# One shared slot pool for raw and split weights, deeper split-ahead in the expert phase, and a two-step hidden-activation split

A Trainium2 kernel in Tile, reviewed for correctness before it was run.

## The reference

~~~python
import jax, jax.numpy as jnp
from jax import lax
import numpy as np
D_MODEL = 1024
BATCH = 1
SEQ = 256
DEPTH = 2
CHUNK = 64
MEM_LEN = 256
HEAD_GROUP = 64
A_WIDTH = 384
B_WIDTH = 320
C_WIDTH = 320
MIX_WIDTH = A_WIDTH + B_WIDTH + C_WIDTH
N_MIX_GROUPS = MIX_WIDTH // HEAD_GROUP
C_GROUPS = C_WIDTH // HEAD_GROUP
A_KERNEL = 31
B_KERNEL = 3
GMLP_BLOCK = 128
PROJ_WIDTH = 2 * A_WIDTH + 3 * B_WIDTH + 2 * C_WIDTH
X_HEADS = 4
X_HEAD_DIM = D_MODEL // X_HEADS
D_FF = 2816
N_EXPERTS = 8
TOP_K = 2
D_EXPERT = 3584
N_DENSE = (DEPTH + 1) // 2
N_MOE = DEPTH // 2
EPS = 1e-6
kernel_name = "hybrid_conv_gmlp_moe_encoder"
def rmsnorm(x, g):
    xf = x.astype(jnp.float32)
    y = xf * lax.rsqrt(jnp.mean(xf * xf, axis=-1, keepdims=True) + EPS)
    return (y * g.astype(jnp.float32)).astype(x.dtype)
def layernorm(x, g, b):
    xf = x.astype(jnp.float32)
    mu = jnp.mean(xf, axis=-1, keepdims=True)
    xc = xf - mu
    var = jnp.mean(xc * xc, axis=-1, keepdims=True)
    y = xc * lax.rsqrt(var + EPS) * g.astype(jnp.float32) + b.astype(jnp.float32)
    return y.astype(x.dtype)
def causal_depthwise_conv(x, w):
    k, c = w.shape
    return lax.conv_general_dilated(
        x, w[:, None, :], window_strides=(1,), padding=[(k - 1, 0)],
        dimension_numbers=("NWC", "WIO", "NWC"), feature_group_count=c)
def chunk_spatial_gate(u, v, ws, bias):
    bsz, s, c = v.shape
    n_blocks = s // GMLP_BLOCK
    chunk_id = jnp.arange(GMLP_BLOCK) // CHUNK
    mask = chunk_id[:, None] >= chunk_id[None, :]
    ws = jnp.where(mask[None], ws, jnp.zeros((), ws.dtype))
    vb = v.reshape(bsz, n_blocks, GMLP_BLOCK, C_GROUPS, HEAD_GROUP)
    mixed = jnp.einsum("gij,bnjgc->bnigc", ws, vb) + bias.T[None, None, :, :, None]
    return u * mixed.reshape(bsz, s, c)
def hybrid_mixer(xn, w_in, conv_a_w, conv_a_b, ln_a_g, ln_a_b, conv_b_w,
                 ln_c_g, ln_c_b, gmlp_ws, gmlp_b, mix_out_g, w_mix_out):
    z = xn @ w_in
    splits = [A_WIDTH, 2 * A_WIDTH, 2 * A_WIDTH + B_WIDTH,
              2 * A_WIDTH + 2 * B_WIDTH, 2 * A_WIDTH + 3 * B_WIDTH]
    a_val, a_gate, b_gate, c_gate, b_in, c_z = jnp.split(z, splits, axis=-1)
    ya = a_val * jax.nn.sigmoid(a_gate)
    ya = causal_depthwise_conv(ya, conv_a_w) + conv_a_b
    ya = jax.nn.silu(layernorm(ya, ln_a_g, ln_a_b))
    yb = b_gate * causal_depthwise_conv(c_gate * b_in, conv_b_w)
    c_z = jax.nn.gelu(c_z)
    c_u, c_v = jnp.split(c_z, 2, axis=-1)
    c_v = layernorm(c_v, ln_c_g, ln_c_b)
    yc = chunk_spatial_gate(c_u, c_v, gmlp_ws, gmlp_b)
    y = jnp.concatenate([ya, yb, yc], axis=-1)
    bsz, s, _ = y.shape
    y = rmsnorm(y.reshape(bsz, s, N_MIX_GROUPS, HEAD_GROUP),
                mix_out_g.reshape(N_MIX_GROUPS, HEAD_GROUP)).reshape(bsz, s, MIX_WIDTH)
    return y @ w_mix_out
def memory_cross_attention(xn, memn, w_xq, w_xkv, w_xo):
    bsz, s, _ = xn.shape
    m = memn.shape[1]
    q = (xn @ w_xq).reshape(bsz, s, X_HEADS, X_HEAD_DIM)
    k, v = jnp.split(memn @ w_xkv, 2, axis=-1)
    k = k.reshape(bsz, m, X_HEADS, X_HEAD_DIM)
    v = v.reshape(bsz, m, X_HEADS, X_HEAD_DIM)
    scores = jnp.einsum("bshd,bmhd->bhsm", q, k).astype(jnp.float32) * (X_HEAD_DIM ** -0.5)
    p = jax.nn.softmax(scores, axis=-1).astype(v.dtype)
    o = jnp.einsum("bhsm,bmhd->bshd", p, v).reshape(bsz, s, D_MODEL)
    return o @ w_xo
def swiglu(x, w_gate, w_up, w_down):
    return (jax.nn.silu(x @ w_gate) * (x @ w_up)) @ w_down
def moe_swiglu(xn, w_router, w_gate, w_up, w_down):
    bsz, s, d = xn.shape
    xt = xn.reshape(-1, d)
    logits = (xt @ w_router).astype(jnp.float32)
    top_vals, top_idx = lax.top_k(logits, TOP_K)
    top_w = jax.nn.softmax(top_vals, axis=-1)
    combine = jnp.sum(jax.nn.one_hot(top_idx, N_EXPERTS, dtype=jnp.float32) * top_w[..., None], axis=1)
    combine = combine.astype(xn.dtype)
    y = jnp.zeros_like(xt)
    for e in range(N_EXPERTS):
        y = y + combine[:, e:e + 1] * swiglu(xt, w_gate[e], w_up[e], w_down[e])
    return y.reshape(bsz, s, d)
def setup_inputs(seed: int = 0) -> dict:
    key = jax.random.key(seed)
    ks = jax.random.split(key, 32)
    f32 = jnp.float32
    def nrm(k, shape, scale):
        return jax.random.normal(k, shape, f32) * scale
    def gain(k, shape):
        return 1.0 + 0.02 * jax.random.normal(k, shape, f32)
    return {
        "x": nrm(ks[0], (BATCH, SEQ, D_MODEL), 1.0),
        "mem": nrm(ks[1], (BATCH, MEM_LEN, D_MODEL), 1.0),
        "norm_mix_g": gain(ks[2], (DEPTH, D_MODEL)),
        "w_in": nrm(ks[3], (DEPTH, D_MODEL, PROJ_WIDTH), D_MODEL ** -0.5),
        "conv_a_w": nrm(ks[4], (DEPTH, A_KERNEL, A_WIDTH), A_KERNEL ** -0.5),
        "conv_a_b": nrm(ks[5], (DEPTH, A_WIDTH), 0.02),
        "ln_a_g": gain(ks[6], (DEPTH, A_WIDTH)),
        "ln_a_b": nrm(ks[7], (DEPTH, A_WIDTH), 0.02),
        "conv_b_w": nrm(ks[8], (DEPTH, B_KERNEL, B_WIDTH), B_KERNEL ** -0.5),
        "ln_c_g": gain(ks[9], (DEPTH, C_WIDTH)),
        "ln_c_b": nrm(ks[10], (DEPTH, C_WIDTH), 0.02),
        "gmlp_ws": nrm(ks[11], (DEPTH, C_GROUPS, GMLP_BLOCK, GMLP_BLOCK), GMLP_BLOCK ** -0.5),
        "gmlp_b": 1.0 + nrm(ks[12], (DEPTH, C_GROUPS, GMLP_BLOCK), 0.1),
        "mix_out_g": gain(ks[13], (DEPTH, MIX_WIDTH)),
        "w_mix_out": nrm(ks[14], (DEPTH, MIX_WIDTH, D_MODEL), MIX_WIDTH ** -0.5),
        "norm_x_g": gain(ks[15], (DEPTH, D_MODEL)),
        "norm_mem_g": gain(ks[16], (DEPTH, D_MODEL)),
        "w_xq": nrm(ks[17], (DEPTH, D_MODEL, D_MODEL), D_MODEL ** -0.5),
        "w_xkv": nrm(ks[18], (DEPTH, D_MODEL, 2 * D_MODEL), D_MODEL ** -0.5),
        "w_xo": nrm(ks[19], (DEPTH, D_MODEL, D_MODEL), D_MODEL ** -0.5),
        "norm_ffn_g": gain(ks[20], (DEPTH, D_MODEL)),
        "ffn_w_gate": nrm(ks[21], (N_DENSE, D_MODEL, D_FF), D_MODEL ** -0.5),
        "ffn_w_up": nrm(ks[22], (N_DENSE, D_MODEL, D_FF), D_MODEL ** -0.5),
        "ffn_w_down": nrm(ks[23], (N_DENSE, D_FF, D_MODEL), D_FF ** -0.5),
        "moe_router": nrm(ks[24], (N_MOE, D_MODEL, N_EXPERTS), D_MODEL ** -0.5),
        "moe_w_gate": nrm(ks[25], (N_MOE, N_EXPERTS, D_MODEL, D_EXPERT), D_MODEL ** -0.5),
        "moe_w_up": nrm(ks[26], (N_MOE, N_EXPERTS, D_MODEL, D_EXPERT), D_MODEL ** -0.5),
        "moe_w_down": nrm(ks[27], (N_MOE, N_EXPERTS, D_EXPERT, D_MODEL), D_EXPERT ** -0.5),
        "norm_final_g": gain(ks[28], (D_MODEL,)),
    }
def reference(x, mem, norm_mix_g, w_in, conv_a_w, conv_a_b, ln_a_g, ln_a_b, conv_b_w,
              ln_c_g, ln_c_b, gmlp_ws, gmlp_b, mix_out_g, w_mix_out, norm_x_g, norm_mem_g,
              w_xq, w_xkv, w_xo, norm_ffn_g, ffn_w_gate, ffn_w_up, ffn_w_down,
              moe_router, moe_w_gate, moe_w_up, moe_w_down, norm_final_g):
    h = x
    for layer in range(DEPTH):
        h = h + hybrid_mixer(rmsnorm(h, norm_mix_g[layer]), w_in[layer], conv_a_w[layer],
                             conv_a_b[layer], ln_a_g[layer], ln_a_b[layer], conv_b_w[layer],
                             ln_c_g[layer], ln_c_b[layer], gmlp_ws[layer], gmlp_b[layer],
                             mix_out_g[layer], w_mix_out[layer])
        h = h + memory_cross_attention(rmsnorm(h, norm_x_g[layer]), rmsnorm(mem, norm_mem_g[layer]),
                                       w_xq[layer], w_xkv[layer], w_xo[layer])
        hn = rmsnorm(h, norm_ffn_g[layer])
        i = layer // 2
        if layer % 2 == 0:
            h = h + swiglu(hn, ffn_w_gate[i], ffn_w_up[i], ffn_w_down[i])
        else:
            h = h + moe_swiglu(hn, moe_router[i], moe_w_gate[i], moe_w_up[i], moe_w_down[i])
    return rmsnorm(h, norm_final_g)
_drawn_inputs = setup_inputs
def setup_inputs(seed=0):
    import zlib
    import numpy as np
    out = dict(_drawn_inputs(seed))
    spreads = {}
    factors = {'ln_c_g': 3.771,
     'ln_c_b': 3.247,
     'norm_x_g': 8.0,
     'norm_mem_g': 3.846,
     'norm_final_g': 7.483,
     'norm_ffn_g': 3.169}
    for name, (base, spread) in spreads.items():
        noise = np.random.default_rng([zlib.crc32(name.encode()), seed]).standard_normal(out[name].shape)
        drawn = base * np.exp(spread * noise) if base else spread * noise
        out[name] = __import__('jax').numpy.asarray(drawn.astype(out[name].dtype))
    for name, factor in factors.items():
        out[name] = (out[name] * factor).astype(out[name].dtype)
    return out
~~~

## The kernel before

This version passed the check below.

Parts that the change does not touch are left out, as marked.

~~~python
import contextlib
import numpy as np
import concourse.bass as bass
from concourse import mybir
F32 = mybir.dt.float32
F32R = mybir.dt.float32r
BF16 = mybir.dt.bfloat16
I32 = mybir.dt.int32
AF = mybir.ActivationFunctionType
OP = mybir.AluOpType
AX = mybir.AxisListType
SP_ = mybir.EngineType.SP
P = 128
D = 1024
S = 256
NT = S // P
KC = D // P
AW, BW, CW = 384, 320, 320
AK, BK = 31, 3
HEADS = 4
FF = 2816
NE = 8
FE = 3584
EPS = 1e-6
RSQRT_SEED = 1597463007.0
C_MIX, C_X, C_MEM, C_FFN, C_OUT = 0, 8, 16, 24, 32
C_AW, C_AB, C_BW, C_GB = 40, 133, 136, 145
NCC = 150
KORD = [6, 7, 4, 5, 3, 0, 1, 2]
ORDER = ["L 13 s b k a 4 k 5 k m 8 g 11 r k k 41 k 68 k 30 x t k 183 v1000 v8 33",
         "7 b s a k k k 4 m g 23 k k r k 42 k 86 v 31 t 14 v4 66"]
TAPS = [(3, 4, 1), (3, 4, 2)]
SCALE_A = [1, 1]
ATTEND = ["q0 q1 S0 q2 S1 T0 q3 O0 T1 S2 S3 O1.T2.T3.O2.O3.",
          "q0 q1 S0 q2 T0 S1 q3 T1 O0 S2 S3 O1..T2 T3.O2 O3.."]
FULL = ["1111111110001100", "0110001111101100"]
SPL = [(j * 512, min(512, FF - j * 512)) for j in range((FF + 511) // 512)]
KEPT = 2
R_BUFS = 16
M_BUFS = 8
SPLIT_BUFS = 3
SPLIT_AHEAD = 3
HALF = 64
SMALL = 4
LEAD = 3
NJ = FE // 512
SMALL_BUFS = 24
def trunk(tc, x, xt_in, mem, mt_in, wa, wb, wc, wl0, wk1, wl1, wff, wmoe, cc, tk, moec, ident_d, gfin, out):
    nc = tc.nc
    PE, ACT, DVE, POOL = nc.tensor, nc.scalar, nc.vector, nc.gpsimd
    with contextlib.ExitStack() as c:
        c.enter_context(tc.manual_schedule())
        cp = c.enter_context(tc.tile_pool(name="cp", bufs=1))
        rp = c.enter_context(tc.tile_pool(name="rp", bufs=R_BUFS))
        mp = c.enter_context(tc.tile_pool(name="mp", bufs=M_BUFS))
        hp = c.enter_context(tc.tile_pool(name="hp", bufs=SPLIT_BUFS))
        sp = c.enter_context(tc.tile_pool(name="sp", bufs=SMALL_BUFS))
        pp = c.enter_context(tc.tile_pool(name="pp", bufs=8, space=bass.MemoryType.PSUM))
        n_ = [0]
        def nm(s):
            n_[0] += 1
            return f"{s}{n_[0]}"
        def R(shape, dt=F32, s="r"):
            return rp.tile(shape, dt, name=nm(s), tag="r")
        def M(shape, dt=F32, s="m"):
            return mp.tile(shape, dt, name=nm(s), tag="m")
        def T(shape, dt=F32):
            return sp.tile(shape, dt, name=nm("t"), tag="t")
        def mm(s="mm"):
            return pp.tile([P, 512], F32, name=nm(s), tag="mm")
        h = [cp.tile([P, D], F32, name=f"h{t}") for t in range(NT)]
        ident = cp.tile([P, P], F32, name="ident")
        cct = cp.tile([P, 2 * NCC], F32, name="cct")
        warm = sp.tile([P, 1], F32, name="warm", tag="t")
# ... lines 75 to 90 left out
        def pop(n):
            while n and bg:
                q = bg.pop(0)
                q.pop(0)()
# ... lines 95 to 97 left out
        class Stream:
            def __init__(self, srcs, ahead):
                self.src = srcs
                self.parts = [(i, j, w, f) for i, (_, w, full) in enumerate(srcs) for j, f in enumerate(full)]
                self.ahead = ahead
                self.raw, self.split, self.nd, self.ns, self.i = {}, {}, 0, 0, 0
                self.tiles = {}
                self.wide = False
            def dma(self, upto, then=None):
                while self.nd < min(upto, len(self.src)):
                    a, w, full = self.src[self.nd]
                    n = len(full)
                    r = R([P, n * w], s="w")
                    if callable(a):
                        a = a()
                    if self.nd:
                        nc.sync.dma_start(out=r, in_=a)
                    else:
                        for j in range(n):
                            nc.sync.dma_start(out=r[:, j * w:(j + 1) * w], in_=a[:, j * w:(j + 1) * w])
                            if then and j == 0:
                                then()
                    self.raw[self.nd] = r
                    self.nd += 1
            def do_split(self):
                c, j, w, full = self.parts[self.ns]
                self.dma(c + 1)
                if full:
                    self.split[self.ns] = self.raw[c][:, j * w:(j + 1) * w]
                    self.ns += 1
                    self.dma(c + self.ahead)
                    return
                n = len(self.src[c][2])
                if c not in self.tiles:
                    self.tiles = {c: (hp.tile([P, n * w], F32R, name=nm("hi"), tag="hi"),
                                      hp.tile([P, n * w], F32R, name=nm("lo"), tag="lo"))}
                hi, lo = self.tiles[c]
                m = n - j if self.wide else 1
                ws = slice(j * w, (j + m) * w)
                r = self.raw[c][:, ws]
                ACT.activation(hi[:, ws], r, AF.Copy)
                DVE.tensor_tensor(lo[:, ws], r, hi[:, ws].bitcast(F32), op=OP.subtract)
                for i in range(j, j + m):
                    ws = slice(i * w, (i + 1) * w)
                    self.split[self.ns] = hi[:, ws], lo[:, ws]
                    self.ns += 1
                self.dma(c + self.ahead)
            def get(self, held=0):
                i = self.i
                c0 = self.parts[i - held][0]
                while (self.ns < min(i + 1 + SPLIT_AHEAD, len(self.parts))
                       and self.parts[self.ns][0] < c0 + SPLIT_BUFS):
                    self.do_split()
                self.i += 1
                return self.split.pop(i)
            def many(self, n):
                return [self.get(held=j) for j in range(n)]
        def mm3(ps, ah, al, bh, bl, start, stop):
            PE.matmul(ps, ah, bh, start=start, stop=False)
            PE.matmul(ps, ah, bl, start=False, stop=False)
            PE.matmul(ps, al, bh, start=False, stop=stop)
        def tok(t):
            return slice(t * P, (t + 1) * P)
        def rsqrt(v, n):
            y, vh = T([P, n]), T([P, n])
            DVE.tensor_scalar(y.bitcast(I32), v.bitcast(I32), -0.5, RSQRT_SEED, op0=OP.mult, op1=OP.add)
            DVE.tensor_scalar(vh, v, -0.5, None, op0=OP.mult)
            a = T([P, n])
            for _ in range(3):
                pop(1)
# ... lines 168 to 177 left out
        class Rms:
            def __init__(self, src):
                self.src = src
                self.nt = len(src)
                self.ss = T([P, self.nt, 2])
            def sq(self, t, n):
# ... lines 184 to 190 left out
            def all(self):
# ... lines 192 to 194 left out
                return self.r()
        def evict_hl(hi, lo, ps):
            ACT.activation(hi, ps, AF.Copy)
            DVE.tensor_tensor(lo, ps, hi.bitcast(F32), op=OP.subtract)
        def evict_bank(items):
            for hi, lo, ps, g in items:
                ACT.activation(hi, ps, AF.Copy, scale=g)
            for hi, lo, ps, g in items:
                DVE.scalar_tensor_tensor(lo, ps, g, hi.bitcast(F32), op0=OP.mult, op1=OP.subtract)
        class XT:
            def __init__(self, s="xt"):
                self.t = [R([P, 2, 4, S], F32R, s=s) for _ in range(2)]
            def hi(self, k, sl=slice(None)):
                return self.t[k // 4][:, 0, k % 4, sl]
            def lo(self, k, sl=slice(None)):
                return self.t[k // 4][:, 1, k % 4, sl]
        def transpose_in(xt, xs, l, gcol, ks):
            for k0 in range(0, len(ks), 2):
                kk = ks[k0:k0 + 2]
                ps = mm().rearrange("p (k s) -> p k s", k=2)
                for j, k in enumerate(kk):
                    for t in range(NT):
                        PE.transpose(ps[:, j, tok(t)], xs[:, t, k * P:(k + 1) * P], ident)
                evict_bank([(xt.hi(k), xt.lo(k), ps[:, j, :], col(l, gcol + k)) for j, k in enumerate(kk)])
        class Norm:
            def __init__(self, l, gcol, split=True, more=()):
# ... lines 221 to 224 left out
            def T(self, t, k0s=(0, 4)):
                for k0 in k0s:
# ... lines 227 to 231 left out
                    if self.split:
                        evict_bank([(self.xt.hi(k, tok(t)), self.xt.lo(k, tok(t)), p_, g) for k, p_, g in src])
                    else:
                        for k, p_, g in src:
                            if k0:
                                ev = lambda k=k, p_=p_, g=g: DVE.tensor_scalar(
                                    self.xf[:, k, tok(t)], p_, g, None, op0=OP.mult)
                                if t:
# ... lines 240 to 244 left out
            def load(self, raw, k0, k1):
                ks = range(k0, k1)
                gs = [col(self.l, self.g + k) for k in ks]
                for k, g in zip(ks, gs):
                    ACT.activation(self.xt.hi(k), raw[:, k, :], AF.Copy, scale=g)
                for k, g in zip(ks, gs):
                    DVE.scalar_tensor_tensor(self.xt.lo(k), raw[:, k, :], g, self.xt.hi(k).bitcast(F32),
                                             op0=OP.mult, op1=OP.subtract)
            def stats(self):
                self.rms.sq(1, 1)
                self.r = self.rms.r()
        def proj_cm(st, xt, ps):
            wh, wl = st.get()
            for k in range(KC):
                w = slice(k * P, (k + 1) * P)
                mm3(ps, wh[:, w], wl[:, w], xt.hi(k), xt.lo(k), k == 0, k == KC - 1)
        def residual(accs, t, n):
            w = slice(n * 512, (n + 1) * 512)
            DVE.tensor_tensor(h[t][:, w], accs[t][n], h[t][:, w], op=OP.add)
        def out_parts(parts, ks, accs, src, first, last, nxt):
            for t in range(NT):
                for n in range(2):
                    w = slice(n * 512, (n + 1) * 512)
                    for i, k in enumerate(ks):
                        a, b = src(k, t)
                        mm3(accs[t][n], a, b, parts[i][0][:, w], parts[i][1][:, w],
                            first and i == 0, last and i == len(ks) - 1)
                    if last:
                        residual(accs, t, n)
                        if t == 1 and n == 0:
                            nxt.T(0)
                        if (t, n) != (1, 1):
                            nxt.rms.sq(t, n)
        def banks():
            return [[mm("acc") for _ in range(2)] for _ in range(NT)]
        def project_out(st, order, src, nxt, hook):
            accs = banks()
            for i, k in enumerate(order[:-3]):
                hook(i)
                out_parts([st.get()], [k], accs, src, i == 0, False, None)
            hook(KC - 3)
            out_parts(st.many(3), order[-3:], accs, src, False, True, nxt)
        mct = cp.tile([P, 256], F32, name="mct")
        rb = mct[:, 0:S]
# ... lines 289 to 306 left out
        class KV:
# ... lines 308 to 317 left out
            def keep_split(self, c):
                hi, lo = R([P, 2, 1024], F32R, s="khi"), R([P, 2, 1024], F32R, s="klo")
                for j in range(2):
                    ACT.activation(hi[:, j], self.raw[:, j], AF.Copy)
                    DVE.tensor_tensor(lo[:, j], self.raw[:, j], hi[:, j].bitcast(F32), op=OP.subtract)
                    self.kept[2 + 2 * c + j] = hi[:, j], lo[:, j]
            def load(self):
                self.mt = R([P, KC, S], s="mt")
# ... lines 326 to 333 left out
            def k_block(self, st):
# ... lines 335 to 342 left out
                for k in range(KC):
                    ks = slice(k * P, (k + 1) * P)
                    if type(w) is tuple:
                        mm3(self.kps[:, d, :], w[0][:, ks], w[1][:, ks], self.ms.hi(k), self.ms.lo(k),
                            k == 0, k == KC - 1)
                    else:
# ... lines 349 to 352 left out
            def split_m(self, halves=(0, 1)):
                if halves[0] == 0:
                    self.ms = XT("ms")
                for i in halves:
# ... lines 357 to 359 left out
                    DVE.tensor_tensor(t[:, 1], src, t[:, 0].bitcast(F32), op=OP.subtract)
            def v_head(self, st, mid=None):
                hd = self.nv
                self.nv += 1
                if hd % 2 == 0:
                    self.v[hd // 2] = R([P, 2, 2, NT, S], F32R, s="v")
                ps = mm().rearrange("p (t s) -> p t s", t=2)
                parts = st.many(2)
                for t in range(NT):
                    for k in range(KC):
                        p_ = parts[k // 4]
                        w = slice((k % 4) * S, (k % 4 + 1) * S)
                        if type(p_) is tuple:
                            mm3(ps[:, t, :], self.ms.hi(k, tok(t)), self.ms.lo(k, tok(t)),
                                p_[0][:, w], p_[1][:, w], k == 0, k == KC - 1)
                        else:
                            PE.matmul(ps[:, t, :], self.mt[:, k, tok(t)], p_[:, w], start=k == 0, stop=k == KC - 1)
                    if t == 0 and mid:
                        mid()
                v = self.v[hd // 2]
                evict_hl(v[:, 0, hd % 2], v[:, 1, hd % 2], ps)
# ... lines 381 to 384 left out
        def token_group(st, xt, nb, width, per, taps, hooks):
            ps = [[mm("z") for _ in range(nb)] for _ in range(NT)]
            for i in range(KC // per):
                wh, wl = st.get()
                pop(taps)
                for t in range(NT):
                    for b in range(nb):
                        for j in range(per):
                            k = i * per + j
                            w = slice((j * nb + b) * width, (j * nb + b + 1) * width)
                            mm3(ps[t][b][:, 0:width], xt.hi(k, tok(t)), xt.lo(k, tok(t)),
                                wh[:, w], wl[:, w], k == 0, k == KC - 1)
                if i in hooks:
                    hooks[i]()
            return [[b[:, 0:width] for b in row] for row in ps]
        def mixer(l, st, kv, norm, start):
# ... lines 401 to 419 left out
            def tap(dst, src, k, n, wc, bc=None):
                w = col(l, wc + k)[0:n]
                if k:
                    return lambda: DVE.scalar_tensor_tensor(dst, src[:, k:k + S], w, dst, op0=OP.mult, op1=OP.add)
                if bc is None:
                    return lambda: ACT.activation(dst, src[:, 0:S], AF.Copy, scale=w)
                return lambda: ACT.activation(dst, src[:, 0:S], AF.Identity, scale=w, bias=col(l, bc)[0:n])
            def a_block(i, hooks):
                z = token_group(st, xt, 1, 2 * P, 4, TAPS[l][0], hooks)
# ... lines 429 to 475 left out
            def ln(dst, src, g, b, on_dve):
# ... lines 477 to 496 left out
                return stats, affine
            def group_rms(c0, n, on_act):
                ng = n // 64
                ss = T([P, NT * ng])
# ... lines 501 to 673 left out
        class Step:
            ahead = before = mid = nxt = half = done = None
        def up(st, s, accs, mid=None):
            np_ = s.w // 128
            per = 1024 // s.w
# ... lines 679 to 684 left out
            if mid:
                parts = st.many(np_)
                for t in range(NT):
                    for i in range(np_):
                        part(i, *parts[i], t)
                        if t == 0 and i == np_ // 2 - 1:
                            mid()
            else:
                for i in range(np_):
# ... lines 694 to 696 left out
        def act_T(s):
            s.ah, s.al = [], []
            both = R([P, NT, 2, 512], F32R, s="ah")
            for t in range(NT):
# ... lines 701 to 706 left out
                s.al.append(al)
        def down(st, s, hook=None):
            nf = s.w // P
            if s.first:
# ... lines 711 to 718 left out
            for f in range(nf):
                wh, wl = st.get()
                for t in range(NT):
                    for n in range(2):
                        w = slice(n * 512, (n + 1) * 512)
                        mm3(accs[t][n], *src(f, t), wh[:, w], wl[:, w], s.first and f == 0, False)
                if f == nf // 2 - 1 and hook:
                    hook()
        def swiglu(st, steps):
            prev = None
            for s in steps:
                if s.before:
                    s.before()
                g = [mm() for _ in range(NT)]
                up(st, s, g, s.mid)
                s.a = []
                for t in range(NT):
                    a = M([P, 512], s="a")
                    ACT.activation(a[:, 0:s.w], g[t][:, 0:s.w], AF.Silu, scale=s.r(t))
                    s.a.append(a)
                if prev:
                    act_T(prev)
                u = [mm() for _ in range(NT)]
                up(st, s, u)
                for t in range(NT):
                    a, b = s.a[t][:, 0:s.w], u[t][:, 0:s.w]
                    DVE.scalar_tensor_tensor(a, b, s.r(t), a, op0=OP.mult, op1=OP.mult)
                if prev:
                    down(st, prev, None if s is not steps[-1] else lambda: act_T(s))
                prev = s
            down(st, prev)
        def dense_ffn(st, norm, nxt, before):
            box = {}
            steps = []
            def first_mid():
                norm.T(1)
                table(AF.Silu)
                norm.stats()
            for i, (c0, w) in enumerate(SPL):
                s = Step()
                s.w, s.box = w, box
                s.x = lambda k, t: (norm.xt.hi(k, tok(t)), norm.xt.lo(k, tok(t)))
                s.r = lambda t: norm.r[:, t:t + 1]
                s.first, s.last = i == 0, i == len(SPL) - 1
                if i == 0:
                    s.mid = first_mid
                s.before = before.get(i)
                if s.last:
                    s.nxt = nxt
                steps.append(s)
            swiglu(st, steps)
        iota = mct[:, 128:256]
        twice = cp.tile([P, HALF], F32, name="twice")
        tri = cp.tile([P, 2, P], BF16, name="tri")
# ... lines 773 to 779 left out
        def route(norm):
# ... lines 781 to 817 left out
            slot = cp.tile([P, NT, NE], F32, name="slot")
            DVE.scalar_tensor_tensor(slot, pos, 1.0, sel, op0=OP.add, op1=OP.mult)
            comb = cp.tile([P, NT, NE], F32, name="comb")
            nmax = cp.tile([P, 1], I32, name="nmax")
            a, dm, ex, w1, w2 = T([P, NT, NE]), T([P, NT, 1]), T([P, NT]), T([P, NT]), T([P, NT])
            slotp = cp.tile([P, NT, NE], F32, name="slotp")
            combp = cp.tile([P, NT, NE], F32, name="combp")
            which = cp.tile([P, NE], I32, name="which")
            bases = cp.tile([P, NE], F32, name="bases")
            no = NE - 1
            sel7 = cp.tile([P, no, no], F32, name="sel7")
# ... lines 829 to 913 left out
        class Place:
            def __init__(self, run, i, small):
                self.run, self.i, self.small = run, i, small
                self.n = HALF if small else P
            def gather(self):
                i, n = self.i, self.n
# ... lines 920 to 942 left out
                def back():
# ... lines 944 to 947 left out
                    ACT.activation(self.scat, ps[:, 0:S], AF.Copy)
                return [one_hot] + [lambda k=k: block(k) for k in range(0, KC, 512 // n)] + [back]
            def prepare(self):
                first, *rest = self.gather()
# ... lines 952 to 964 left out
                DVE.scalar_tensor_tensor(h[t][:, w], ps, self.run.comb[:, t, self.i:self.i + 1], h[t][:, w],
                                         op0=OP.mult, op1=OP.add)
            def done(self):
                later.append(lambda: None)
                for n in range(2):
                    for t in range(NT):
                        later.append(lambda t=t, n=n: self.part(t, n))
        class Block:
            def __init__(self, st, place, j):
                self.st, self.place, self.first, self.last = st, place, j == 0, j == NJ - 1
                self.small = place.small
            def product(self, x, out, items, first, last):
                if self.small:
                    ops = [(x[:, f].rearrange("p i s -> p (i s)"), it[i]) for i in range(2) for f, *it in items]
                else:
                    ops = [(x[:, f, i], w) for f, wh, wl in items for i, w in ((0, wh), (0, wl), (1, wh))]
                for i, (a, w) in enumerate(ops):
                    PE.matmul(out, a, w, start=first and i == 0, stop=last and i == len(ops) - 1)
            def up(self, out):
                for c in range(2):
                    items = []
                    for i, (wh, wl) in enumerate(self.st.many(2)):
                        items += [(4 * c + 2 * i + q, wh[:, q * 512:(q + 1) * 512], wl[:, q * 512:(q + 1) * 512])
                                  for q in range(2)]
                    self.product(self.place.xg, out, items, c == 0, c == 1)
            def copy(self, ps):
                m = M([P, 512], s="gu")
                ACT.activation(m, ps, AF.Copy)
                return m
            def turn(self, m):
                n = self.place.n
                ps = mm()
                for f in range(4):
                    w = m[:, f * P:(f + 1) * P]
                    if self.small:
                        PE.matmul(ps[:, f * n:(f + 1) * n], w, twice, start=True, stop=True)
                    else:
                        PE.transpose(ps[:, f * n:(f + 1) * n], w, ident)
                return ps[:, 0:4 * n]
            def gate(self):
                g = mm()
                self.up(g)
                if self.small:
                    self.g = self.copy(g)
                else:
                    self.a = M([P, 512], s="a")
                    ACT.activation(self.a, g, AF.Silu)
            def value(self):
                u = mm()
                self.up(u)
                if self.small:
                    self.u = self.copy(u)
                else:
                    DVE.tensor_tensor(self.a, u, self.a, op=OP.mult)
            def gated(self):
                if self.small:
                    ps = self.turn(self.g)
                    self.a = M([P, 4 * HALF], s="a")
                    ACT.activation(self.a, ps, AF.Silu)
            def hidden(self):
                n = self.place.n
                if self.small:
                    ps = self.turn(self.u)
                    self.hl = M([P, 4, 2, n], F32R, s="hl")
                    DVE.tensor_tensor(self.a, ps, self.a, op=OP.mult)
                    v = self.a.rearrange("p (f s) -> p f s", f=4)
                else:
                    v = self.turn(self.a).rearrange("p (f s) -> p f s", f=4)
                    self.hl = R([P, 4, 2, n], F32R, s="hl")
                hi, lo = self.hl[:, :, 0], self.hl[:, :, 1]
                ACT.activation(hi, v, AF.Copy)
                DVE.tensor_tensor(lo, v, hi.bitcast(F32), op=OP.subtract)
            def down(self, hook=None, end=None):
                p = self.place
                if self.first:
                    p.acc = [mm("acc") for _ in range(2)]
                for c in range(2):
                    parts = self.st.many(2)
                    for n in range(2):
                        w = slice(n * 512, (n + 1) * 512)
                        items = [(2 * c + i, wh[:, w], wl[:, w]) for i, (wh, wl) in enumerate(parts)]
                        self.product(self.hl, p.acc[n], items, self.first and c == 0, self.last and c == 1)
                        if self.last and c == 1:
                            p.half(n, p.acc[n])
                    if c == 0 and hook:
                        hook()
                if self.last:
                    (end or p.done)()
        class Run:
# ... lines 1054 to 1058 left out
                self.saved.append(R([P, NT, D], s="hs"))
                for t in range(NT):
                    ACT.activation(self.saved[0][:, t, :], h[t], AF.Copy)
            def blocks(self, st, steps, before):
                fin = Final()
                prev = None
                todo = [Block(st, p, j) for p, j in steps]
                for i, b in enumerate(todo):
                    last = i == len(todo) - 1
                    if i in before:
                        before[i]()
                    if last:
                        fin.load()
                    b.gate()
                    pe_later()
                    if prev:
                        prev.hidden()
                    pe_later()
                    b.value()
                    pe_later()
                    b.gated()
                    if prev:
                        prev.down(b.hidden if last else None)
                    pe_later()
                    prev = b
                while later:
                    pe_later()
                table(AF.Sqrt)
                prev.down(end=lambda: fin.all(prev.place.part))
        def merged():
            large = [(p, j) for p in [0] + list(range(1 + SMALL, NE)) for j in range(NJ)]
            small = [(p, j) for p in range(1, 1 + SMALL) for j in range(NJ)]
            order = large[:LEAD]
            for i in range(max(len(large) - LEAD, len(small))):
                order += small[i:i + 1] + large[LEAD + i:LEAD + i + 1]
            return order
        def chunks(order, at):
            src = []
            for i, (p, j) in enumerate(order):
                src += [at(p, 6 * j + c) for c in range(4)]
                if i:
                    q, k = order[i - 1]
                    src += [at(q, 6 * k + c) for c in (4, 5)]
            q, k = order[-1]
            src += [at(q, 6 * k + c) for c in (4, 5)]
            return [(a, 1024, (False, False)) for a in src]
        where = {}
        def dynamic(p, i):
            if not p:
                return wmoe[0, i]
            def ap():
                if p not in where:
                    where[p] = nc.values_load(where["tile"][0:1, p:p + 1], engines=[SP_], min_val=1, max_val=NE - 1)
                return wmoe[bass.ds(where[p], 1), i].rearrange("o p w -> (o p) w")
            return ap
        def moe(st, routed, weights, sort, combine):
            slot, comb, slotp, combp, which, bases, nmax, r, saved = routed
            where["tile"] = which
            order = merged()
            run = Run(slotp, combp, r, saved)
            places = [Place(run, p, 1 <= p <= SMALL) for p in range(NE)]
            places[0].run = Run(slot, comb, r, saved)
            st.wide = True
            first = places[0].gather()
            later.append(first.pop())
            later.append(combine)
            for i, f in enumerate(first):
                f()
                if i == 0:
                    for _ in range(2):
                        st.do_split()
                    weights()
                    sort()
            st.ahead = R_BUFS - 7
            before = {}
            at = {x: i for i, x in enumerate(order)}
            def add(i, f):
                before.setdefault(i, []).append(f)
            add(LEAD, run.save)
            for p in range(1, NE):
                add(max(1, at[p, 0] - 3), places[p].prepare)
            run.blocks(st, [(places[p], j) for p, j in order],
                       {i: lambda fs=fs: [f() for f in fs] for i, fs in before.items()})
        def moe_rest(routed):
            slot, comb, slotp, combp, which, bases, nmax, r, saved = routed
            here = T([P, NT, NE])
            DVE.tensor_tensor(here, slot, bases.unsqueeze(1).to_broadcast([P, NT, NE]), op=OP.subtract)
            run = Run(here, comb, r, saved)
            places = [Place(run, p, False) for p in range(NE)]
            order = [(p, j) for p in range(NE) for j in range(NJ)]
            st = Stream(chunks(order, lambda p, i: wmoe[p, i]), R_BUFS - 7)
            st.wide = True
            for f in places[0].gather():
                f()
            run.blocks(st, [(places[p], j) for p, j in order],
                       {NJ * p - 1: places[p].prepare for p in range(1, NE)})
        def seq(a, n, w, full=None):
            full = full or (False,) * (n * a.shape[0])
            return [(a[i], w, full[i * n:(i + 1) * n]) for i in range(a.shape[0])]
        def group(l):
            return seq(wa[l], 2, 1024) + seq(wb[l], 2, 3 * BW) + seq(wc[l], 2, 2 * CW)
        def rest(l, a):
            f = tuple(x == "1" for x in FULL[l])
            n = l * KEPT
            f = f[2 * (l + n):14] + (False,) * 8 + f[14:16] + (False,) * 16
            return seq(a[n:], 2, 1024, f)
        one = (FULL[1][0] == "1",), (FULL[1][1] == "1",)
        st = Stream(group(0) + rest(0, wl0) + seq(wff, 2, 1024) + seq(wk1[0:1], 1, 1024, one[0]) + group(1)
                    + seq(wk1[1:2], 1, 1024, one[1]) + rest(1, wl1) + chunks(merged(), dynamic), 3)
        st.dma(2, load_first)
        load_rest()
# ... lines 1170 to 1183 left out
        attention(0, st, kv, norm, nxt)
        st.ahead = 4
        kv1 = KV(1)
        norm, nxt = nxt, Norm(1, C_MIX)
        steps = {0: [kv1.load], 1: [kv1.prep], 2: [kv1.split_m]}
        for c in range(KEPT):
            steps.setdefault(c + 1, []).append(lambda c=c: kv1.keep_load(c))
            steps.setdefault(c + 2, []).insert(0, lambda c=c: kv1.keep_split(c))
        dense_ffn(st, norm, nxt, {i: lambda fs=fs: [f() for f in fs] for i, fs in steps.items()})
        st.ahead = 3
        load_moe()
        norm = nxt
        def start1():
            kv1.k_block(st)
            table(AF.Sigmoid)
            norm.T(1)
            norm.stats()
        norm = mixer(1, st, kv1, norm, start1)
        nxt = Norm(1, C_FFN, split=False)
        attention(1, st, kv1, norm, nxt)
        st.ahead = R_BUFS - 2
        routed, *pieces = route(nxt)
        moe(st, routed, *pieces)
        nv = nc.values_load(routed[6][0:1, 0:1], min_val=0, max_val=S)
        with tc.If(nv > P):
            moe_rest(routed)
def _halves(blocks):
    a = np.stack(blocks)
    n = a.shape[0]
    return np.ascontiguousarray(a.reshape(n // 2, 2, P, 1024).transpose(0, 2, 1, 3).reshape(n // 2, P, 2048))
def _cm(w, cols):
    return w[:, cols].reshape(KC, P, P).transpose(1, 0, 2).reshape(P, 1024)
def _groups(a):
    w = a["w_in"]
    ga = np.stack([_halves([
        np.concatenate([w[l][:, o + i * P:o + (i + 1) * P] for o in (0, AW)], 1)
        .reshape(2, 4, P, 2 * P)[g].transpose(1, 0, 2).reshape(P, 1024)
        for i in range(3) for g in range(2)]) for l in range(2)])
    out = [ga]
    for c0, n in ((2 * AW, 3 * BW), (2 * AW + 3 * BW, 2 * CW)):
        v = w[:, :, c0:c0 + n]
        out.append(np.ascontiguousarray(
            v.reshape(2, KC // 2, 2, P, n).transpose(0, 1, 3, 2, 4).reshape(2, KC // 2, P, 2 * n)))
# ... lines 1227 to 1244 left out
def _ffn_blocks(wg, wu, wd, spl):
    def up(w, c0, n):
        per = 1024 // n
        b = w[:, c0:c0 + n].reshape(KC // per, per, P, n)
        return [b[i].transpose(1, 0, 2).reshape(P, 1024) for i in range(KC // per)]
    def dn(c0, n):
        return [wd[c0 + f * P:c0 + (f + 1) * P] for f in range(n // P)]
    return [(up(wg, c0, n), up(wu, c0, n), dn(c0, n)) for c0, n in spl]
def _pipeline(steps):
    blocks = []
    prev = None
    for g, u, d in steps:
        blocks += g + u
        if prev is not None:
            blocks += prev
        prev = d
    return blocks + prev
def _layout(a):
    a = {k: np.asarray(v) for k, v in a.items()}
# ... lines 1264 to 1273 left out
    for e in range(NE):
        steps = _ffn_blocks(a["moe_w_gate"][0, e], a["moe_w_up"][0, e], a["moe_w_down"][0, e],
                            [(j * 512, 512) for j in range(NJ)])
        moe.append(_halves([b for s in steps for p in s for b in p]))
    f["wmoe"] = np.stack(moe)
    cc = np.zeros((2, P, NCC), np.float32)
    tk = np.zeros((2, P, 2048), np.float32)
# ... lines 1281 to 1307 left out
_INS = ["x", "x_t", "mem", "mem_t", "wa", "wb", "wc", "wl0", "wk1", "wl1", "wff", "wmoe", "cc", "tk", "moec", "ident", "gfin"]
_OUTS = [((S, D), "float32")]
def kernel(**inputs):
    import concourse.bacc as _bacc
    import concourse.tile as _tile
    from concourse.bass_utils import run_bass_kernel_spmd as _run
    laid = _layout(inputs)
    nc = _bacc.Bacc("TRN2", target_bir_lowering=False, num_devices=1)
    arrays, args = {}, []
    for name in _INS:
        a = np.ascontiguousarray(laid[name])
        arrays[f"in_{name}_dram"] = a
        args.append(nc.dram_tensor(f"in_{name}_dram", a.shape, mybir.dt.from_np(a.dtype), kind="ExternalInput").ap())
    for i, (shape, dtype) in enumerate(_OUTS):
        dt = mybir.dt.from_np(np.dtype(dtype))
        args.append(nc.dram_tensor(f"out_{i}_dram", shape, dt, kind="ExternalOutput").ap())
# ... lines 1324 to 1328 left out
~~~

## The change

The hi/lo split tiles leave their own pool and share tag `r` with the raw weight tiles, so the same SBUF can serve as either load depth or split depth. In the expert phase the stream splits further ahead (`WIDE_AHEAD`, `WIDE_BUFS`) and keeps fewer raw loads in flight (`WIDE_LOAD`). The prefetch before routing is stated in terms of `LEAD`, the number of leading blocks whose weights do not depend on the sorted expert order. `Block.hidden` is divided so that the hi/lo split of the previous block's activations runs midway through the next block's value product.

~~~diff
--- before.py
+++ after.py
@@ -35,12 +35,13 @@
           "q0 q1 S0 q2 T0 S1 q3 T1 O0 S2 S3 O1..T2 T3.O2 O3.."]
 FULL = ["1111111110001100", "0110001111101100"]
 SPL = [(j * 512, min(512, FF - j * 512)) for j in range((FF + 511) // 512)]
 KEPT = 2
-R_BUFS = 16
+R_BUFS = 22
 M_BUFS = 8
-SPLIT_BUFS = 3
-SPLIT_AHEAD = 3
+SPLIT_BUFS, SPLIT_AHEAD = 3, 3
+WIDE_BUFS, WIDE_AHEAD = 5, 8
+WIDE_LOAD = 5
 HALF = 64
 SMALL = 4
 LEAD = 3
 NJ = FE // 512
@@ -52,9 +53,8 @@
         c.enter_context(tc.manual_schedule())
         cp = c.enter_context(tc.tile_pool(name="cp", bufs=1))
         rp = c.enter_context(tc.tile_pool(name="rp", bufs=R_BUFS))
         mp = c.enter_context(tc.tile_pool(name="mp", bufs=M_BUFS))
-        hp = c.enter_context(tc.tile_pool(name="hp", bufs=SPLIT_BUFS))
         sp = c.enter_context(tc.tile_pool(name="sp", bufs=SMALL_BUFS))
         pp = c.enter_context(tc.tile_pool(name="pp", bufs=8, space=bass.MemoryType.PSUM))
         n_ = [0]
         def nm(s):
@@ -128,10 +128,10 @@
                     self.dma(c + self.ahead)
                     return
                 n = len(self.src[c][2])
                 if c not in self.tiles:
-                    self.tiles = {c: (hp.tile([P, n * w], F32R, name=nm("hi"), tag="hi"),
-                                      hp.tile([P, n * w], F32R, name=nm("lo"), tag="lo"))}
+                    self.tiles = {c: (R([P, n * w], F32R, s="hi"),
+                                      R([P, n * w], F32R, s="lo"))}
                 hi, lo = self.tiles[c]
                 m = n - j if self.wide else 1
                 ws = slice(j * w, (j + m) * w)
                 r = self.raw[c][:, ws]
@@ -144,10 +144,10 @@
                 self.dma(c + self.ahead)
             def get(self, held=0):
                 i = self.i
                 c0 = self.parts[i - held][0]
-                while (self.ns < min(i + 1 + SPLIT_AHEAD, len(self.parts))
-                       and self.parts[self.ns][0] < c0 + SPLIT_BUFS):
+                ahead, bufs = (WIDE_AHEAD, WIDE_BUFS) if self.wide else (SPLIT_AHEAD, SPLIT_BUFS)
+                while self.ns < min(i + 1 + ahead, len(self.parts)) and self.parts[self.ns][0] < c0 + bufs:
                     self.do_split()
                 self.i += 1
                 return self.split.pop(i)
             def many(self, n):
@@ -979,10 +979,12 @@
                 else:
                     ops = [(x[:, f, i], w) for f, wh, wl in items for i, w in ((0, wh), (0, wl), (1, wh))]
                 for i, (a, w) in enumerate(ops):
                     PE.matmul(out, a, w, start=first and i == 0, stop=last and i == len(ops) - 1)
-            def up(self, out):
+            def up(self, out, mid=None):
                 for c in range(2):
+                    if c and mid:
+                        mid()
                     items = []
                     for i, (wh, wl) in enumerate(self.st.many(2)):
                         items += [(4 * c + 2 * i + q, wh[:, q * 512:(q + 1) * 512], wl[:, q * 512:(q + 1) * 512])
                                   for q in range(2)]
@@ -1008,11 +1010,11 @@
                     self.g = self.copy(g)
                 else:
                     self.a = M([P, 512], s="a")
                     ACT.activation(self.a, g, AF.Silu)
-            def value(self):
+            def value(self, mid=None):
                 u = mm()
-                self.up(u)
+                self.up(u, mid)
                 if self.small:
                     self.u = self.copy(u)
                 else:
                     DVE.tensor_tensor(self.a, u, self.a, op=OP.mult)
@@ -1021,17 +1023,16 @@
                     ps = self.turn(self.g)
                     self.a = M([P, 4 * HALF], s="a")
                     ACT.activation(self.a, ps, AF.Silu)
             def hidden(self):
+                if self.small:
+                    DVE.tensor_tensor(self.a, self.turn(self.u), self.a, op=OP.mult)
+                else:
+                    self.a = self.turn(self.a)
+            def parts(self):
                 n = self.place.n
-                if self.small:
-                    ps = self.turn(self.u)
-                    self.hl = M([P, 4, 2, n], F32R, s="hl")
-                    DVE.tensor_tensor(self.a, ps, self.a, op=OP.mult)
-                    v = self.a.rearrange("p (f s) -> p f s", f=4)
-                else:
-                    v = self.turn(self.a).rearrange("p (f s) -> p f s", f=4)
-                    self.hl = R([P, 4, 2, n], F32R, s="hl")
+                self.hl = (M if self.small else R)([P, 4, 2, n], F32R, s="hl")
+                v = self.a.rearrange("p (f s) -> p f s", f=4)
                 hi, lo = self.hl[:, :, 0], self.hl[:, :, 1]
                 ACT.activation(hi, v, AF.Copy)
                 DVE.tensor_tensor(lo, v, hi.bitcast(F32), op=OP.subtract)
             def down(self, hook=None, end=None):
@@ -1073,13 +1074,16 @@
                     pe_later()
                     if prev:
                         prev.hidden()
                     pe_later()
-                    b.value()
+                    b.value(prev and prev.parts)
                     pe_later()
                     b.gated()
+                    def hidden():
+                        b.hidden()
+                        b.parts()
                     if prev:
-                        prev.down(b.hidden if last else None)
+                        prev.down(hidden if last else None)
                     pe_later()
                     prev = b
                 while later:
                     pe_later()
@@ -1128,9 +1132,9 @@
                     for _ in range(2):
                         st.do_split()
                     weights()
                     sort()
-            st.ahead = R_BUFS - 7
+            st.ahead = WIDE_LOAD
             before = {}
             at = {x: i for i, x in enumerate(order)}
             def add(i, f):
                 before.setdefault(i, []).append(f)
@@ -1145,9 +1149,9 @@
             DVE.tensor_tensor(here, slot, bases.unsqueeze(1).to_broadcast([P, NT, NE]), op=OP.subtract)
             run = Run(here, comb, r, saved)
             places = [Place(run, p, False) for p in range(NE)]
             order = [(p, j) for p in range(NE) for j in range(NJ)]
-            st = Stream(chunks(order, lambda p, i: wmoe[p, i]), R_BUFS - 7)
+            st = Stream(chunks(order, lambda p, i: wmoe[p, i]), WIDE_LOAD)
             st.wide = True
             for f in places[0].gather():
                 f()
             run.blocks(st, [(places[p], j) for p, j in order],
@@ -1200,9 +1204,9 @@
             norm.stats()
         norm = mixer(1, st, kv1, norm, start1)
         nxt = Norm(1, C_FFN, split=False)
         attention(1, st, kv1, norm, nxt)
-        st.ahead = R_BUFS - 2
+        st.ahead = 6 * LEAD - 3
         routed, *pieces = route(nxt)
         moe(st, routed, *pieces)
         nv = nc.values_load(routed[6][0:1, 0:1], min_val=0, max_val=S)
         with tc.If(nv > P):
~~~

## The check

The check is the build for the chip, then a run in the instruction-level simulator with its race detector on. The run must end, and the outputs must be finite and agree with the reference within bounds. The ways it can end:

A. it passes
B. a data race: two accesses to the same memory (SBUF, PSUM or DRAM) that nothing orders, a PSUM bank conflict among them
C. a semaphore race: a wait that different increments can meet, or an increment or clear that is not ordered with a wait and can change what the wait sees
D. deadlock or hang: instructions wait on each other for ever, whether the build finds the cycle, the simulator stops, or the run times out
E. NaN or inf turns up in an output or on the way
F. wrong values: finite, but they differ from the reference by more than the check allows
G. a read of memory that was never written or still holds another tile's data, or an access out of bounds
H. the build refuses the kernel: no space, an operand or instruction that the hardware rules do not allow, or a check of the builder such as low-precision accumulation
I. the chip stops the program with an error

## The review, before the run

**SBUF space.** Before, the pools took 16 slots plus 2 tags × 3 slots, all of up to 2048 fp32, so 22 × 8 KiB. Now `R_BUFS = 22` takes the same 176 KiB. No growth.

**Narrow phases.** `SPLIT_BUFS, SPLIT_AHEAD = 3, 3` are unchanged. At most 16 R tiles plus 6 split tiles fit in 22. A stalled raw load can now hold back a later hi/lo tile of the same tag, which is a small deadlock risk.

**Steady expert phase.** `parts[ns][0] < c0 + 5` allows 5 split chunks, or 10 slots. `dma(c + 5)` leaves 4 raws. That is 14 of 22, leaving 8 for `xg`, `hs` and `hl`. Before, 8 raws of 16 also left 8.

**Start of the expert phase.** About 20 slots hold weights, `xg` takes another, and the first `get` also splits m3 and m4. This overcommits the pool. The matmuls on m0 depend on neither split, so PE can free m0's pair while ACT and DVE wait. It looks live but tight.

**`hidden`/`parts`.** `prev.parts` runs between the two halves of `b.value`, before `prev.down` reads `hl`. The first block passes None. The last block's hook calls both steps in order. For large places `self.a` becomes a PSUM slice, held for half a product longer. Four accumulators, the turn bank, `u` and `g` make seven of eight banks. Numerics are unchanged.

**Prefetch before the sort: least trusted.** `dynamic` reads `which` through `nc.values_load(where["tile"][0:1, p:p + 1], ...)` when the chunk's DMA is written out. No chunk of a place p ≥ 1 may therefore be loaded before `which` is written.

Static chunks: `chunks` gives 4 for block 0 and 6 each for blocks 1 and 2, so 16 (m0..m15). `merged` puts (1, 0) fourth, so m16 is the first dynamic chunk.

Split pointer on entry to `moe`: attention ends with five single gets and `st.many(3)` over the 8 output-projection parts x0..x7 in chunks X0..X3. Parts x8 and x9 are m0.
- Get x5: ns < 9 and chunk < X2 + 3, so x8 is split.
- Get x6 (held 1): `c0` is still X2 and ns < 10, so x9 is split.
- Get x7 (held 2): x10 belongs to m1 = X2 + 3, so it stops.

m0 is thus already wholly split. The two `st.do_split()` calls in `moe` run wide and take m1 and m2, not m0 and m1.

With `st.ahead = 6 * LEAD - 3` = 15:
- The m1 split calls `dma(m1 + 15)`, which loads through m15, all static.
- The m2 split calls `dma(m2 + 15)`, which loads through **m16**.

The old value, `R_BUFS - 2` = 14, stopped the second call exactly at m15. The new value is one too large for a split that ends at m2.

Loading m16 calls `ap()`. `where["tile"]` is set, so there is no KeyError, but `weights()` and `sort()` come after the two splits. The body that fills `which` is not shown. The place order, `sel7` and the deferred `sort` piece all point to `sort`. The SP load then has no earlier write to depend on, so it reads a never-written tile. `where[1]` would also cache that index for all of place 1's chunks. A value above `max_val=NE - 1` would also address `wmoe` out of bounds.

It would pass only if the main body of `route` writes `which` before it returns. The build might instead report the unwritten tile as a scheduling deadlock or a builder error.

**Other checks.** The expert-0 chunks are static and safe. `moe_rest` uses only static indices, and its `WIDE_LOAD` depth is small. DMA and engine ordering on tiles comes from Tile.

Chances: A 0.15, B 0.02, C 0.01, D 0.13, E 0.01, F 0.04, G 0.57, H 0.06, I 0.01.

Forecast: G

## The result

The version read memory that it had not written, or went out of bounds.

~~~text
RuntimeError: Attempt to read data for sbuf tensor which_5674 (id: 594) accessed memory that's uninitialized
~~~

## The repair

A later version passed the same check. Against the failing version:

~~~diff
--- before.py
+++ after.py
@@ -1199,19 +1199,19 @@
         norm = nxt
         def start1():
             kv1.k_block(st)
             table(AF.Sigmoid)
             norm.T(1)
             norm.stats()
         norm = mixer(1, st, kv1, norm, start1)
         nxt = Norm(1, C_FFN, split=False)
         attention(1, st, kv1, norm, nxt)
-        st.ahead = 6 * LEAD - 3
+        st.ahead = 6 * LEAD - 4
         routed, *pieces = route(nxt)
         moe(st, routed, *pieces)
         nv = nc.values_load(routed[6][0:1, 0:1], min_val=0, max_val=S)
         with tc.If(nv > P):
             moe_rest(routed)
 def _halves(blocks):
     a = np.stack(blocks)
     n = a.shape[0]
     return np.ascontiguousarray(a.reshape(n // 2, 2, P, 1024).transpose(0, 2, 1, 3).reshape(n // 2, P, 2048))
~~~

## Why

The fault is one line: `st.ahead = 6 * LEAD - 3`. It sets how far raw loads run ahead while the routing is still unfinished. With `LEAD = 3` it is 15; the version before had `R_BUFS - 2` = 14.

**How many chunks may be loaded early.** `merged()` puts three blocks of place 0 first, `order = large[:LEAD]`, and then the first block of place 1. `chunks` emits 4 chunks for the first block and 6 for each of the next two (4 of its own, 2 of the block before). That makes 16 chunks, m0 to m15, all of place 0, for which `dynamic` returns `wmoe[0, i]`. Chunk m16 is the first of block (1, 0). Its source is a callable that runs `nc.values_load(where["tile"][0:1, p:p + 1], ...)`, a read of `which`.

**How far the early splits reach.** If attention ends with the eight output-projection parts, taken as five single `get` calls and `st.many(3)`, the `get` calls for the last three also split both halves of m0. They stop at m1, which is X2 + `SPLIT_BUFS`, where X2 is the chunk held by that `many(3)`. The two `st.do_split()` calls in `moe` then run with `st.wide = True` and take m1 and m2 whole.

Each call ends in `self.dma(c + self.ahead)`, which loads every chunk below that index:
- m1 gives 1 + 15 = 16, so loading ends at m15.
- m2 gives 2 + 15 = 17, so m16 is loaded as well.

`dma` evaluates `if callable(a): a = a()` at that moment. In `moe` the calls `weights()` and `sort()` come after the two splits. The read of `which` is therefore written out before the write, nothing earlier can satisfy it, and the simulator stops with "sbuf tensor which_5674 (id: 594) accessed memory that's uninitialized".

**The repair.** `st.ahead = 6 * LEAD - 4` is 14. The m2 split then asks for 2 + 14 = 16 and stops at m15. Chunk m16 is loaded only by a later split, after `weights()` and `sort()` have been called. This cures the fault: the read moves behind the write, and no check is weakened. The bound is the number of leading static chunks, 6 · `LEAD` − 2, less the index of the last chunk split before the sort, which is 2.

Nothing else in the change was touched by the repair, and the repaired version passes. The shared tag `r` with `R_BUFS = 22`, `WIDE_BUFS`, `WIDE_AHEAD`, `WIDE_LOAD`, the `mid` argument and the `hidden`/`parts` division therefore did not have to change to cure this failure.

**Not settled.** The lines that write `which` are left out, so whether `sort` or another piece writes it is inferred. The body of `attention` is left out too, so the split position on entry to `moe` is a reading of `project_out` and `get`. The one-step repair and the tool message both agree with it. The message names the tensor, not the reading line. The `values_load` in `dynamic` is the only read of `which` in the printed code.

## On a chip

By the code, it would do harm: the index would come from whatever the SBUF bytes of `which` held, and `where[p]` keeps it for every chunk of place 1, so a wrong expert's weights or an address outside `wmoe` would be fetched unless those bytes happened to hold the right index. An out-of-range address can abort the DMA, which the Trainium skill's page "Debugging Trainium Hangs" lists as a common cause of a hang; what the bytes would hold, and what `min_val` and `max_val` do at run time, is not shown.

## The review in hindsight

The review was right, and named the line and the mechanism. The deciding step was to work out which chunks the two early splits really take: "The two `st.do_split()` calls in `moe` run wide and take m1 and m2, not m0 and m1." With m0 and m1 the new value 15 would stop exactly at m15 and look correct. Counting `get` with its `held` argument through the last `st.many(3)` showed the extra chunk, and comparison with the old 14 confirmed it.

Two flaws. That "attention ends with five single gets" is stated as fact, although the body of `attention` is left out; it should have been marked as an assumption drawn from `project_out`.

The slot count at the start of the expert phase ended in "It looks live but tight" and a 0.13 for deadlock without an exact count. The repaired version passes with the same pools and one raw load fewer. The failing version also got as far as reading data, which suggests its build found no slot cycle.

## What to carry to other kernels

When a prefetch depth is rewritten in other terms, compute its old and new values and find the last item it reaches, starting from where the stream's pointer really stands rather than from the start of the phase. If a source is resolved lazily from an on-chip index, that last item must fall before the first one that needs the index, for as long as the index is unwritten. Look-ahead in the preceding phase can already have moved the pointer, and one chunk is enough to put the read before the write.
